# A change to a kernel

A Trainium2 kernel in Tile. Each change is traced through the code before it is run; then its result is given, and at the end why.

## The inputs

From the reference program:

~~~python
D_MODEL = 1024
BATCH = 1
SEQ = 512
DEPTH = 2
HEAD_DIM = 64
ATTN_WIDTH = D_MODEL // 2
CONV_WIDTH = D_MODEL - ATTN_WIDTH
N_ATTN_HEADS = ATTN_WIDTH // HEAD_DIM
N_CONV_GROUPS = CONV_WIDTH // HEAD_DIM
IN_PROJ_WIDTH = 3 * ATTN_WIDTH + 3 * CONV_WIDTH
CONV_K = 3
ROPE_DIM = HEAD_DIM // 4
ROPE_THETA = 500000.0
DILATED_BRANCHES = ((128, 1), (512, 4), (2048, 16))
FFN_HIDDEN = ((8 * D_MODEL // 3 + 255) // 256) * 256
RMS_EPS = 1e-6
NEG_INF = -1e30
kernel_name = "hybrid_dilated_attn_shortconv_encoder"
_drawn_inputs = setup_inputs
def setup_inputs(seed: int = 0) -> dict:
    key = jax.random.key(seed)
    ks = jax.random.split(key, 16)
    f32 = jnp.float32
    def gain(k, shape):
        return 1.0 + 0.02 * jax.random.normal(k, shape, f32)
    x = jax.random.normal(ks[0], (BATCH, SEQ, D_MODEL), f32)
    offsets = jax.random.randint(ks[1], (BATCH, 1), 0, 1024, dtype=jnp.int32)
    positions = (jnp.arange(SEQ, dtype=jnp.int32)[None, :] + offsets).astype(jnp.int32)
    return {
        "x": x,
        "positions": positions,
        "pre_mix_norm": gain(ks[2], (DEPTH, D_MODEL)),
        "w_in": jax.random.normal(ks[3], (DEPTH, D_MODEL, IN_PROJ_WIDTH), f32) * D_MODEL ** -0.5,
        "conv_w": jax.random.normal(ks[4], (DEPTH, CONV_K, CONV_WIDTH), f32) * CONV_K ** -0.5,
        "attn_out_norm": gain(ks[5], (DEPTH, ATTN_WIDTH)),
        "conv_out_norm": gain(ks[6], (DEPTH, CONV_WIDTH)),
        "w_out": jax.random.normal(ks[7], (DEPTH, D_MODEL, D_MODEL), f32) * D_MODEL ** -0.5,
        "post_mix_norm": gain(ks[8], (DEPTH, D_MODEL)),
        "pre_ffn_norm": gain(ks[9], (DEPTH, D_MODEL)),
        "w_gate_up": jax.random.normal(ks[10], (DEPTH, D_MODEL, 2 * FFN_HIDDEN), f32) * D_MODEL ** -0.5,
        "w_down": jax.random.normal(ks[11], (DEPTH, FFN_HIDDEN, D_MODEL), f32) * FFN_HIDDEN ** -0.5,
        "post_ffn_norm": gain(ks[12], (DEPTH, D_MODEL)),
    }
def setup_inputs(seed=0):
    import zlib
    import numpy as np
    out = dict(_drawn_inputs(seed))
    spreads = {}
    factors = {'attn_out_norm': 3.064, 'conv_out_norm': 3.359, 'post_ffn_norm': 3.426}
    for name, (base, spread) in spreads.items():
        noise = np.random.default_rng([zlib.crc32(name.encode()), seed]).standard_normal(out[name].shape)
        drawn = base * np.exp(spread * noise) if base else spread * noise
        out[name] = __import__('jax').numpy.asarray(drawn.astype(out[name].dtype))
    for name, factor in factors.items():
        out[name] = (out[name] * factor).astype(out[name].dtype)
    return out
~~~

## The kernel

This version passes the check below. Lines that stand in the diff are not repeated here, as marked.

~~~python
from contextlib import ExitStack
import numpy as np
import concourse.bass as bass
import concourse.tile as tile
from concourse import mybir
from concourse._compat import with_exitstack
from concourse.masks import make_identity
F32 = mybir.dt.float32
F32R = mybir.dt.float32r
I32 = mybir.dt.int32
AF = mybir.ActivationFunctionType
ALU = mybir.AluOpType
PSUM = bass.MemoryType.PSUM
P = 128
S = 512
D = 1024
DEPTH = 2
NT = S // P
KT = D // P
FFN = 2816
# ... lines 21 to 29 stand in the diff
    rest = two_pi
    for _ in range(2):
        m, e = np.frexp(rest)
        p = np.ldexp(np.floor(np.ldexp(m, 11)), int(e) - 11)
        parts.append(float(p))
        rest -= p
    parts.append(float(np.float32(rest)))
    return parts
@with_exitstack
def encoder(ctx: ExitStack, tc: tile.TileContext, x, pos, freqs, mask, cols, rows, w, out):
    nc = tc.nc
    cpool = ctx.enter_context(tc.tile_pool(name="cpool", bufs=1))
    sb = ctx.enter_context(tc.tile_pool(name="sb", bufs=1))
    ps = ctx.enter_context(tc.tile_pool(name="ps", bufs=1, space=PSUM))
    uid = [0]
    def nm(base):
        uid[0] += 1
        return f"{base}_{uid[0]}"
    def big(shape, dt=F32):
        return sb.tile(shape, dt, tag="big", bufs=12, name=nm("big"))
    def tmp(shape, dt=F32):
        return sb.tile(shape, dt, tag="tmp", bufs=4, name=nm("tmp"))
    def mid(shape, dt=F32):
# ... lines 53 to 60 stand in the diff
        nc.sync.dma_start(xt, x[t * P:(t + 1) * P, :])
        x_sb.append(xt)
    def load_row(l, i):
        g = sb.tile([P, D], F32, tag="gain", bufs=2, name=nm("gain"))
        nc.scalar.dma_start(g, rows[l, i].partition_broadcast(P))
        return g
    gain0 = load_row(0, 0)
    ident = cpool.tile([P, P], F32, tag="ident", name="ident")
    make_identity(nc, ident)
    col_sb = cpool.tile([P, DEPTH, 20], F32, tag="cols", name="col_sb")
    nc.scalar.dma_start(col_sb, cols)
    pos_sb = cpool.tile([P, NT], I32, tag="pos", name="pos_sb")
    nc.scalar.dma_start(pos_sb, pos)
    frq_sb = cpool.tile([P, 8], F32, tag="frq", name="frq_sb")
    nc.scalar.dma_start(frq_sb, freqs.partition_broadcast(P))
    mask_sb = cpool.tile([P, 896], F32, tag="mask", name="mask_sb")
# ... lines 77 to 96 stand in the diff
        nc.tensor.matmul(o, sl, mh, start=False, stop=stop)
    def rsqrt_mean(s0, s1, n, k):
        v = small(k)
        if s1 is None:
            nc.vector.tensor_scalar(v, s0, n * EPS, None, op0=ALU.add)
        else:
            nc.vector.tensor_scalar(v, s0, s1, n * EPS, op0=ALU.add, op1=ALU.add)
        yi = small(k, I32)
        nc.vector.tensor_scalar(yi, v.bitcast(I32), 1, None, op0=ALU.logical_shift_right)
        y = small(k)
        nc.vector.tensor_scalar(y.bitcast(I32), yi, -1.0, float(0x5F3759DF), op0=ALU.mult, op1=ALU.add)
        for it in range(3):
            f = float(n) ** 0.5 if it == 2 else 1.0
            t = small(k)
            if k == 1:
                nc.vector.scalar_tensor_tensor(t, y, v, y, op0=ALU.mult, op1=ALU.mult)
            else:
                nc.vector.tensor_mul(t, y, y)
                nc.vector.tensor_mul(t, t, v)
            nc.vector.tensor_scalar(t, t, -0.5 * f, 1.5 * f, op0=ALU.mult, op1=ALU.add)
            y2 = small(k)
            nc.vector.tensor_mul(y2, y, t)
# ... lines 119 to 133 stand in the diff
            hi = hT[0][g][:, :, t * P:(t + 1) * P]
# ... lines 135 to 155 stand in the diff
        for t in range(NT):
            nc.vector.tensor_scalar(ang[:, t, :], frq_sb, posf[:, t:t + 1], None, op0=ALU.mult)
        a = ang.rearrange("p t f -> p (t f)")
        k = small(32)
        kc = small(32)
        nc.vector.tensor_scalar(k, a, float(1.0 / (2 * np.pi)), MAGIC, op0=ALU.mult, op1=ALU.add)
        nc.vector.tensor_scalar(k, k, -MAGIC, None, op0=ALU.add)
        nc.vector.tensor_scalar(kc, k, 1.0 / 2048.0, MAGIC, op0=ALU.mult, op1=ALU.add)
        nc.vector.tensor_scalar(kc, kc, -MAGIC, 2048.0, op0=ALU.add, op1=ALU.mult)
        nc.vector.tensor_sub(k, k, kc)
        parts = _pi_parts()
        for c in parts:
            for kk in (kc, k):
                nc.vector.scalar_tensor_tensor(a, kk, -c, a, op0=ALU.mult, op1=ALU.add)
        nc.vector.tensor_scalar(k, a, float(1.0 / (2 * np.pi)), MAGIC, op0=ALU.mult, op1=ALU.add)
        nc.vector.tensor_scalar(k, k, -MAGIC, None, op0=ALU.add)
        for c in parts:
# ... lines 173 to 185 stand in the diff
            nc.gpsimd.memset(nat, 1.0 - which)
            src = sn if which else cs
            for hd in range(2):
                lo8 = nat[:, :, hd * 64:hd * 64 + 8]
                hi8 = nat[:, :, hd * 64 + 8:hd * 64 + 16]
                if which:
                    nc.vector.tensor_scalar(lo8, src, -1.0, None, op0=ALU.mult)
# ... lines 193 to 199 stand in the diff
            nc.scalar.copy(tab, b)
            tabs.append(tab)
        return tabs
    SWAP = [(i + 8) % 16 if i < 16 else i for i in range(32)]
    def rope_split(acc, tabs, hi, lo):
        a = tmp([P, S])
        s = tmp([P, S])
        nc.vector.tensor_mul(a, acc, tabs[0])
        nc.vector.stream_shuffle(s, acc, SWAP)
        nc.vector.tensor_mul(s, s, tabs[1])
# ... lines 210 to 249 stand in the diff
        nc.scalar.activation(hi, src, AF.Copy, scale=gcol)
        nc.vector.scalar_tensor_tensor(lo, src, gcol, hi.bitcast(F32), op0=ALU.mult, op1=ALU.subtract)
        if idx == 0:
            nc.scalar.activation(sq, src, AF.Square)
        else:
# ... lines 255 to 260 stand in the diff
        nc.vector.tensor_mul(z, c, u)
        y = tmp([P, S])
        nc.vector.tensor_scalar(y, z, tap[:, 1:2], None, op0=ALU.mult)
        nc.vector.scalar_tensor_tensor(y[:, 1:], z[:, :S - 1], tap[:, 0:1], y[:, 1:], op0=ALU.mult, op1=ALU.add)
# ... lines 265 to 314 stand in the diff
                    held["u", i] = t
                else:
# ... lines 317 to 371 stand in the diff
            return acth[m // 2][:, m % 2, 0, :], acth[m // 2][:, m % 2, 1, :]
        def split(m, src):
# ... lines 374 to 383 stand in the diff
                nc.vector.tensor_mul(sg, accs[1], sg)
                split(m, sg)
            else:
# ... lines 387 to 444 stand in the diff
    for l in range(DEPTH):
        wi = w_in[l].reshape(KT, P, 3072)
# ... lines 447 to 456 stand in the diff
            order += [1536 + i * P, 2560 + i * P, 2048 + i * P]
        for k in range(6):
            chunks.append(two(order[2 * k], order[2 * k + 1]))
        wo = w_out[l].reshape(2, 4, P, 2, 512)
        for f in range(2):
            for c in range(2):
                chunks.append(wo[c, :, :, f, :].transpose(1, 0, 2).reshape(P, 2048))
        wg = w_gate_up[l].reshape(KT, P, 2, MT, P)
        for m in range(MT):
            chunks.append(wg[:, :, :, m, :].transpose(1, 0, 2, 3).reshape(P, 2048))
        wd = w_down[l].reshape(MT, P, 2, 512).transpose(2, 0, 1, 3).reshape(2 * MT, P, 512)
        for c in range(11):
            chunks.append(wd[4 * c:4 * c + 4].transpose(1, 0, 2).reshape(P, 2048))
        for c in chunks:
            out[n] = c
            n += 1
    return out
def _columns(attn_out_norm, conv_out_norm, conv_w):
    out = np.empty((P, DEPTH, 20), np.float32)
    for l in range(DEPTH):
        out[:, l, C_ATT:C_ATT + 4] = attn_out_norm[l].reshape(4, P).T
        out[:, l, C_CNV:C_CNV + 4] = conv_out_norm[l].reshape(4, P).T
        out[:, l, C_TAP:C_TAP + 12] = conv_w[l].reshape(3, 4, P).transpose(2, 1, 0).reshape(P, 12)
    return out
def _mask_table():
    d = np.arange(896)[None, :] - 384 - np.arange(P)[:, None]
    a = np.abs(d)
    c = (a <= 64).astype(int) + ((a <= 256) & (d % 4 == 0)) + (d % 16 == 0)
    t = np.full(d.shape, -1e30)
    t[c > 0] = 8.0 * np.log(c[c > 0])
    return t.astype(np.float32)
def kernel(**inputs):
    import concourse.bacc as _bacc
    from concourse.bass_utils import run_bass_kernel_spmd as _run
    a = {k: np.ascontiguousarray(np.asarray(v)) for k, v in inputs.items()}
    arrays = {
        "in_x": a["x"].reshape(S, D),
        "in_pos": np.ascontiguousarray(a["positions"].reshape(NT, P).T),
        "in_freqs": np.power(np.float32(500000.0), -np.arange(0, 16, 2, dtype=np.float32) / np.float32(16)),
        "in_mask": _mask_table(),
        "in_cols": _columns(a["attn_out_norm"], a["conv_out_norm"], a["conv_w"]),
        "in_rows": np.stack([a["pre_mix_norm"], a["post_mix_norm"], a["pre_ffn_norm"], a["post_ffn_norm"]], axis=1),
        "in_w": _weight_chunks(a["w_in"], a["w_out"], a["w_gate_up"], a["w_down"]),
    }
    nc = _bacc.Bacc("TRN2", target_bir_lowering=False, num_devices=1)
    args = [nc.dram_tensor(k, v.shape, mybir.dt.from_np(v.dtype), kind="ExternalInput").ap() for k, v in arrays.items()]
    args.append(nc.dram_tensor("out_0_dram", (S, D), F32, kind="ExternalOutput").ap())
    with tile.TileContext(nc) as tc:
        encoder(tc, *args)
    r = _run(nc, [arrays], core_ids=[0])
    return r.results[0]["out_0_dram"].reshape(1, S, D)
~~~

## The check

Each version is built for the chip and then run in the instruction-level simulator with its race detector on. The run must end, and the outputs must be finite and agree with the reference within bounds. A version can fail by a data race, a semaphore race, a deadlock, NaN or inf, wrong values, a read of memory that it has not written, or a refusal by the build. The simulator fills memory that was never written with NaN and refuses most reads of bytes that still belong to an earlier tile. Tile gives a tile its slot at its first write; tiles of one tag take their slots in the order in which the code first writes them, while other ready work may be reordered; a deadlock over slots is found when the kernel is built.

## Change 1, to the kernel above

~~~diff
--- before.py
+++ after.py
@@ -21,9 +21,11 @@
 MT = FFN // P
 NCHUNK = 49
 EPS = 1e-6
-NCOL = 36
 MAGIC = 12582912.0
 C_ATT, C_CNV, C_TAP = 0, 4, 8
+RAW_AHEAD, LOOK, WBUFS = 1, 3, 4
+NDIRECT = 6
+PACE = (1,)
 def _pi_parts():
     two_pi = 2.0 * np.pi
     parts = []
@@ -53,8 +55,8 @@
         return sb.tile(shape, dt, tag="mid", bufs=3, name=nm("mid"))
     def small(n, dt=F32):
         return sb.tile([P, n], dt, tag="small", bufs=24, name=nm("small"))
-    def bank(tag="acc", shape=(P, 512)):
-        return ps.tile(list(shape), F32, tag=tag, bufs=5 if tag == "acc" else 3, name=nm(tag))
+    def bank(tag):
+        return ps.tile([P, 512], F32, tag=tag, bufs={"acc": 4, "att": 3, "pv": 1}[tag], name=nm(tag))
     x_sb = []
     for t in range(NT):
         xt = cpool.tile([P, D], F32, tag=f"x{t}", name=f"x{t}")
@@ -77,20 +79,28 @@
     nc.scalar.dma_start(mask_sb, mask)
     ones = cpool.tile([P, 2], F32, tag="ones", name="ones")
     nc.gpsimd.memset(ones, 1.0)
-    class Halves:
-        pass
-    def load_chunk(l, c):
-        raw = sb.tile([P, 2048], F32, tag="raw", bufs=2, name=nm("raw"))
-        nc.sync.dma_start(raw, w[l * NCHUNK + c])
-        res = []
-        for h in range(2):
-            hi = sb.tile([P, 1024], F32R, tag="wh", bufs=4, name=nm("wh"))
-            lo = sb.tile([P, 1024], F32R, tag="wl", bufs=4, name=nm("wl"))
-            src = raw[:, h * 1024:(h + 1) * 1024]
-            nc.scalar.copy(hi, src)
-            nc.vector.tensor_sub(lo, src, hi.bitcast(F32))
-            res.append((hi, lo))
-        return res
+    raws = {}
+    halves = {}
+    def split_half(i):
+        if i >= 2 * DEPTH * NCHUNK or i in halves:
+            return
+        n = i // 2
+        for c in range(n, min(n + RAW_AHEAD, DEPTH * NCHUNK - 1) + 1):
+            if c not in raws:
+                raws[c] = sb.tile([P, 2048], F32, tag="raw", bufs=RAW_AHEAD + 1, name=nm("raw"))
+                nc.sync.dma_start(raws[c], w[c])
+        src = raws[n][:, (i % 2) * 1024:(i % 2) * 1024 + 1024]
+        hi = sb.tile([P, 1024], F32R, tag="wh", bufs=WBUFS, name=nm("wh"))
+        lo = sb.tile([P, 1024], F32R, tag="wl", bufs=WBUFS, name=nm("wl"))
+        nc.scalar.copy(hi, src)
+        nc.vector.tensor_sub(lo, src, hi.bitcast(F32))
+        halves[i] = (hi, lo)
+    def take(n, h, keep=None):
+        i = 2 * n + h
+        keep = i if keep is None else keep
+        for k in range(i, min(i + LOOK, keep + WBUFS - 1) + 1):
+            split_half(k)
+        return halves[i]
     def mm3(o, sh, sl, mh, ml, start, stop):
         nc.tensor.matmul(o, sh, mh, start=start, stop=False)
         nc.tensor.matmul(o, sh, ml, start=False, stop=False)
@@ -119,15 +129,17 @@
             y = y2
         return y
     def new_hT():
-        return ([big([P, 4, S], F32R) for _ in range(2)], [big([P, 4, S], F32R) for _ in range(2)])
-    def norm_tile(t, gain, hT):
+        return [[big([P, 4, S], F32R) for _ in range(2)] for _ in range(2)]
+    def normed(t, gain):
         h = mid([P, D])
         ss = small(1)
         nc.scalar.activation(h, x_sb[t], AF.Square, accum_out=ss)
         r = rsqrt_mean(ss, None, D, 1)
         nc.vector.scalar_tensor_tensor(h, x_sb[t], r, gain, op0=ALU.mult, op1=ALU.mult)
+        return h
+    def transposed(t, h, hT, tag):
         for g in range(2):
-            b = bank("aux")
+            b = bank(tag)
             for k in range(4):
                 nc.tensor.transpose(b[:, k * P:(k + 1) * P], h[:, (4 * g + k) * P:(4 * g + k + 1) * P], ident)
             b4 = b.rearrange("p (k t) -> p k t", k=4)
@@ -135,21 +147,20 @@
             lo = hT[1][g][:, :, t * P:(t + 1) * P]
             nc.scalar.copy(hi, b4)
             nc.vector.tensor_sub(lo, b4, hi.bitcast(F32))
-    def stat_w(halves, kt, kper, width, off):
-        hi, lo = halves[kt // kper]
-        b = (kt % kper) * width + off
-        return hi[:, b:b + P], lo[:, b:b + P]
-    def proj_pair(halves, hT, cuts=((0, S),)):
-        accs = [bank(), bank()]
-        for (c0, c1) in cuts:
-            for kt in range(KT):
-                for m in range(2):
-                    sh, sl = stat_w(halves, kt, 4, 256, m * P)
-                    mh = hT[0][kt // 4][:, kt % 4, c0:c1]
-                    ml = hT[1][kt // 4][:, kt % 4, c0:c1]
-                    mm3(accs[m][:, c0:c1], sh, sl, mh, ml, kt == 0, kt == KT - 1)
+    def pair_part(n, accs, hT, c0, c1, step=None, keep=None):
+        for kt in range(KT):
+            hi, lo = take(n, kt // 4, keep)
+            for m in range(2):
+                b = (kt % 4) * 256 + m * P
+                mm3(accs[m][:, c0:c1], hi[:, b:b + P], lo[:, b:b + P], hT[0][kt // 4][:, kt % 4, c0:c1],
+                    hT[1][kt // 4][:, kt % 4, c0:c1], kt == 0, kt == KT - 1)
+            if step is not None:
+                step()
+    def pair_full(n, hT, step=None):
+        accs = [bank("acc"), bank("acc")]
+        pair_part(n, accs, hT, 0, S, step)
         return accs
-    def rotary_tables():
+    def rotary_values():
         posf = small(NT)
         nc.vector.tensor_copy(posf, pos_sb)
         ang = cpool.tile([P, NT, 8], F32, tag="ang", name="ang")
@@ -173,13 +184,14 @@
             nc.vector.scalar_tensor_tensor(a, k, -c, a, op0=ALU.mult, op1=ALU.add)
         lim = 3.1415925
         nc.vector.tensor_scalar(a, a, lim, -lim, op0=ALU.min, op1=ALU.max)
-        r = ang
         sn = cpool.tile([P, NT, 8], F32, tag="sn", name="sn")
         cs = cpool.tile([P, NT, 8], F32, tag="cs", name="cs")
-        nc.scalar.activation(sn, r, AF.Sin)
+        nc.scalar.activation(sn, ang, AF.Sin)
         nc.vector.scalar_tensor_tensor(a, a, -1.0, a, op0=ALU.mult, op1=ALU.max)
         nc.vector.tensor_scalar(a, a, -1.0, float(np.pi / 2), op0=ALU.mult, op1=ALU.add)
-        nc.scalar.activation(cs, r, AF.Sin)
+        nc.scalar.activation(cs, ang, AF.Sin)
+        return cs, sn
+    def rotary_tables(cs, sn):
         tabs = []
         for which in range(2):
             nat = mid([P, NT, P])
@@ -193,7 +205,7 @@
                 else:
                     nc.vector.tensor_copy(lo8, src)
                 nc.vector.tensor_copy(hi8, src)
-            b = bank("aux")
+            b = bank("att")
             for t in range(NT):
                 nc.tensor.transpose(b[:, t * P:(t + 1) * P], nat[:, t, :], ident)
             tab = cpool.tile([P, S], F32, tag=f"rot{which}", name=f"rot{which}")
@@ -210,40 +222,6 @@
         nc.vector.tensor_add(a, a, s)
         nc.scalar.copy(hi, a)
         nc.vector.tensor_sub(lo, a, hi.bitcast(F32))
-    def attention(pair, qk, V, merged, l, sq):
-        o = bank()
-        for half in range(2):
-            PT = [mid([P, NT, 2 * P]) for _ in range(2)]
-            for qi in range(2):
-                qt = 2 * half + qi
-                q0 = qt * P
-                for hd in range(2):
-                    r = slice(hd * 64, hd * 64 + 64)
-                    sc = bank("aux")
-                    mm3(sc, qk[r, 0, q0:q0 + P], qk[r, 1, q0:q0 + P], qk[r, 2, :], qk[r, 3, :], True, True)
-                    sm = tmp([P, S])
-                    mx = small(1)
-                    off = 384 - P * qt
-                    nc.vector.tensor_tensor_reduce(sm, sc, mask_sb[:, off:off + S], 1.0, -3e38,
-                                                   op0=ALU.add, op1=ALU.max, accum_out=mx)
-                    nm_ = small(1)
-                    nc.vector.tensor_scalar(nm_, mx, -0.125, None, op0=ALU.mult)
-                    den = small(1)
-                    nc.scalar.activation(sm, sm, AF.Exp, bias=nm_, scale=0.125, accum_out=den)
-                    rden = small(1)
-                    nc.vector.reciprocal(rden, den)
-                    nc.vector.tensor_scalar(sm, sm, rden, None, op0=ALU.mult)
-                    tp = bank("aux")
-                    for k in range(NT):
-                        nc.tensor.transpose(tp[:, k * P:(k + 1) * P], sm[:, k * P:(k + 1) * P], ident)
-                    dst = PT[hd][:, :, qi * P:(qi + 1) * P]
-                    nc.scalar.copy(dst, tp.rearrange("p (k q) -> p k q", k=NT))
-            for k in range(NT):
-                for hd in range(2):
-                    hc = (2 * pair + hd) * 64
-                    nc.tensor.matmul(o[hd * 64:hd * 64 + 64, half * 256:half * 256 + 256],
-                                     V[:, k, hc:hc + 64], PT[hd][:, k, :], start=k == 0, stop=k == NT - 1)
-        finish_merged(o, pair, col_sb[:, l, C_ATT + pair:C_ATT + pair + 1], merged, pair, sq)
     def finish_merged(src, idx, gcol, merged, kt, sq):
         hi = merged[kt // 2][:, kt % 2, 0, :]
         lo = merged[kt // 2][:, kt % 2, 1, :]
@@ -255,6 +233,70 @@
             t = tmp([P, S])
             nc.scalar.activation(t, src, AF.Square)
             nc.gpsimd.tensor_add(sq, sq, t)
+    def attention(l, qks, V, merged, sq):
+        state = {"tail": None}
+        def scores(pair, qt, hd):
+            r = slice(hd * 64, hd * 64 + 64)
+            qk = qks[pair]
+            q0 = qt * P
+            sc = bank("att")
+            mm3(sc, qk[r, 0, q0:q0 + P], qk[r, 1, q0:q0 + P], qk[r, 2, :], qk[r, 3, :], True, True)
+            sm = tmp([P, S])
+            mx = small(1)
+            off = 384 - P * qt
+            nc.vector.tensor_tensor_reduce(sm, sc, mask_sb[:, off:off + S], 1.0, -3e38,
+                                           op0=ALU.add, op1=ALU.max, accum_out=mx)
+            neg = small(1)
+            nc.vector.tensor_scalar(neg, mx, -0.125, None, op0=ALU.mult)
+            den = small(1)
+            nc.scalar.activation(sm, sm, AF.Exp, bias=neg, scale=0.125, accum_out=den)
+            rden = small(1)
+            nc.vector.reciprocal(rden, den)
+            nc.vector.tensor_scalar(sm, sm, rden, None, op0=ALU.mult)
+            return sm
+        def turned(sm, dst):
+            tp = bank("att")
+            for k in range(NT):
+                nc.tensor.transpose(tp[:, k * P:(k + 1) * P], sm[:, k * P:(k + 1) * P], ident)
+            nc.scalar.copy(dst, tp.rearrange("p (k q) -> p k q", k=NT))
+        def weighted(pair, half, PT, o):
+            for k in range(NT):
+                for hd in range(2):
+                    hc = (2 * pair + hd) * 64
+                    nc.tensor.matmul(o[hd * 64:hd * 64 + 64, half * 256:half * 256 + 256],
+                                     V[:, k, hc:hc + 64], PT[hd][:, k, :], start=k == 0, stop=k == NT - 1)
+            if half == 1:
+                finish_merged(o, pair, col_sb[:, l, C_ATT + pair:C_ATT + pair + 1], merged, pair, sq)
+        waiting = []
+        o = None
+        for pair in range(4):
+            for half in range(2):
+                PT = None
+                for qi in range(2):
+                    for hd in range(2):
+                        sm = scores(pair, 2 * half + qi, hd)
+                        yield
+                        if len(waiting) >= 1:
+                            waiting.pop(0)()
+                            yield
+                        if PT is None:
+                            PT = [mid([P, NT, 2 * P]) for _ in range(2)]
+                            if half == 0:
+                                o = bank("pv")
+                        def stage(sm=sm, dst=PT[hd][:, :, qi * P:(qi + 1) * P], last=qi == 1 and hd == 1,
+                                  a=(pair, half, PT, o)):
+                            turned(sm, dst)
+                            if last:
+                                state["tail"] = a
+                        waiting.append(stage)
+                        if state["tail"] is not None and not (qi == 0 and hd == 0):
+                            weighted(*state["tail"])
+                            state["tail"] = None
+                            yield
+        while waiting:
+            waiting.pop(0)()
+            yield
+        weighted(*state["tail"])
     def conv_tile(i, u, b, c, merged, l, sq):
         tap = col_sb[:, l, C_TAP + 3 * i:C_TAP + 3 * i + 3]
         z = tmp([P, S])
@@ -265,50 +307,61 @@
         nc.vector.scalar_tensor_tensor(y[:, :S - 1], z[:, 1:], tap[:, 2:3], y[:, :S - 1], op0=ALU.mult, op1=ALU.add)
         nc.vector.tensor_mul(y, y, b)
         finish_merged(y, i, col_sb[:, l, C_CNV + i:C_CNV + i + 1], merged, 4 + i, sq)
-    def row_scales(sq):
-        b = bank("aux")
+    def row_scales(sq, tag):
+        b = bank(tag)
         for t in range(NT):
             nc.tensor.matmul(b[:, 2 * t:2 * t + 2], sq[:, t * P:(t + 1) * P], ones, start=True, stop=True)
         s = small(8)
         nc.vector.tensor_copy(s, b[:, 0:8])
         return rsqrt_mean(s, None, 512, 8)
-    def layer(l, hT, gain_next):
-        tabs = tables
-        first = l == 0
-        qks = [None] * 4
-        def qk_chunk(j, cuts=((0, S),)):
-            accs = proj_pair(load_chunk(l, chunk_qk[j]), hT, cuts)
-            qk = big([P, 4, S], F32R)
-            rope_split(accs[0], tabs, qk[:, 0, :], qk[:, 1, :])
-            rope_split(accs[1], tabs, qk[:, 2, :], qk[:, 3, :])
-            qks[j] = qk
-        chunk_qk = [0, 3, 4, 5]
-        merged = None
-        qk_chunk(0)
-        vacc = [bank() for _ in range(NT)]
-        for c in range(2):
-            halves = load_chunk(l, 1 + c)
-            for k in range(4):
-                kt = 4 * c + k
-                mh, ml = (z[:, (k % 2) * 512:(k % 2) * 512 + 512] for z in halves[k // 2])
-                for t in range(NT):
-                    sh = hT[0][c][:, k, t * P:(t + 1) * P]
-                    sl = hT[1][c][:, k, t * P:(t + 1) * P]
-                    mm3(vacc[t], sh, sl, mh, ml, kt == 0, kt == KT - 1)
+    def in_proj_attention(l, hT, h, tables):
+        base = l * NCHUNK
         V = big([P, NT, S])
         for t in range(NT):
-            nc.scalar.copy(V[:, t, :], vacc[t])
-        merged = [big([P, 2, 2, S], F32R) for _ in range(4)]
+            for i in (t, t + 1):
+                if i < NT and h[i] is not None and (i == t or h[0] is None):
+                    transposed(i, h[i], hT, "acc")
+                    h[i] = None
+            acc = bank("acc")
+            for kt in range(KT):
+                hi, lo = take(base + kt // 4, (kt % 4) // 2, 2 * base if t < NT - 1 else None)
+                c = (kt % 2) * 512
+                mm3(acc, hT[0][kt // 4][:, kt % 4, t * P:(t + 1) * P], hT[1][kt // 4][:, kt % 4, t * P:(t + 1) * P],
+                    hi[:, c:c + 512], lo[:, c:c + 512], kt == 0, kt == KT - 1)
+            nc.scalar.copy(V[:, t, :], acc)
+        if tables is None:
+            tables = rotary_tables(*rotary_values())
+        qks = [None] * 4
+        merged = [None] * 4
         sq_a = sb.tile([P, S], F32, tag="sqa", bufs=1, name=nm("sqa"))
         sq_c = sb.tile([P, S], F32, tag="sqc", bufs=1, name=nm("sqc"))
-        usb = [None] * 4
-        order = [("u", 0), ("c", 0), ("b", 0), ("u", 1), ("c", 1), ("b", 1),
-                 ("u", 2), ("c", 2), ("b", 2), ("u", 3), ("c", 3), ("b", 3)]
+        att = attention(l, qks, V, merged, sq_a)
+        count = [0]
+        def advance():
+            for _ in range(PACE[count[0] % len(PACE)]):
+                next(att, None)
+            count[0] += 1
+        for j in range(4):
+            if j == 1:
+                merged[0:2] = [big([P, 2, 2, S], F32R) for _ in range(2)]
+            seen = [0]
+            def step():
+                seen[0] += 1
+                if j > 1 or (j == 1 and seen[0] > 4):
+                    advance()
+            accs = pair_full(base + 2 + j, hT, step)
+            qk = big([P, 4, S], F32R)
+            rope_split(accs[0], tables, qk[:, 0, :], qk[:, 1, :])
+            rope_split(accs[1], tables, qk[:, 2, :], qk[:, 3, :])
+            qks[j] = qk
+        merged[2:4] = [big([P, 2, 2, S], F32R) for _ in range(2)]
+        kinds = ["u", "c", "b"] * 4
         held = {}
-        def conv_chunk(n):
-            accs = proj_pair(load_chunk(l, 6 + n), hT)
+        for n in range(6):
+            accs = pair_full(base + 6 + n, hT, advance)
             for m in range(2):
-                kind, i = order[2 * n + m]
+                i, kind = divmod(2 * n + m, 3)
+                kind = "ucb"[kind]
                 if kind == "u":
                     t = sb.tile([P, S], F32, tag="u", bufs=2, name=nm("u"))
                     nc.scalar.copy(t, accs[m])
@@ -317,55 +370,58 @@
                     held[kind, i] = accs[m]
                 if kind == "b":
                     conv_tile(i, held["u", i], held["b", i], held["c", i], merged, l, sq_c)
-        attention(0, qks[0], V, merged, l, sq_a)
-        for j in range(1, 4):
-            qk_chunk(j)
-            attention(j, qks[j], V, merged, l, sq_a)
-        for n in range(6):
-            conv_chunk(n)
+        for _ in att:
+            pass
+        return merged, sq_a, sq_c, tables
+    def out_proj(l, merged, sq_a, sq_c):
+        base = l * NCHUNK + 12
         gpost = load_row(l, 1)
         gffn = load_row(l, 2)
-        rs_a = row_scales(sq_a)
-        rs_c = row_scales(sq_c)
         mix = [big([P, 2, D]) for _ in range(2)]
         ssq = [small(2) for _ in range(NT)]
-        hT2 = None
-        for f in range(2):
-            ha = load_chunk(l, 12 + 2 * f)
-            hc = load_chunk(l, 13 + 2 * f)
-            if f == 1:
-                hT2 = new_hT()
-            accs = [[None, None] for _ in range(NT)]
-            def part(t, which):
-                acc = bank()
-                for k in range(4):
-                    kt = 4 * which + k
-                    mh, ml = (z[:, (k % 2) * 512:(k % 2) * 512 + 512] for z in (ha, hc)[which][k // 2])
-                    st = merged[kt // 2]
-                    sh = st[:, kt % 2, 0, t * P:(t + 1) * P]
-                    sl = st[:, kt % 2, 1, t * P:(t + 1) * P]
-                    mm3(acc, sh, sl, mh, ml, k == 0, k == 3)
-                return acc
-            for t in range(NT):
-                m = mix[t // 2][:, t % 2, f * 512:f * 512 + 512]
-                a = part(t, 0)
-                nc.scalar.activation(m, a, AF.Copy, scale=rs_a[:, 2 * t:2 * t + 1])
-                c = part(t, 1)
-                nc.vector.scalar_tensor_tensor(m, c, rs_c[:, 2 * t:2 * t + 1], m, op0=ALU.mult, op1=ALU.add)
-                j = tmp([P, S])
-                nc.scalar.activation(j, m, AF.Square, accum_out=ssq[t][:, f:f + 1])
-                nc.gpsimd.tensor_mul(m, m, gpost[:, f * 512:f * 512 + 512])
-                if f == 1:
-                    r = rsqrt_mean(ssq[t][:, 0:1], ssq[t][:, 1:2], D, 1)
-                    nc.vector.scalar_tensor_tensor(x_sb[t], mix[t // 2][:, t % 2, :], r, x_sb[t],
-                                                   op0=ALU.mult, op1=ALU.add)
-                    norm_tile(t, gffn, hT2)
+        hT = None
+        hs = [None] * NT
+        def part(t, f, which, tag):
+            acc = bank(tag)
+            for k in range(4):
+                kt = 4 * which + k
+                hi, lo = take(base + 2 * f + which, k // 2, 2 * (base + 2 * f + (which if f == 0 else 0)) if t < NT - 1 else None)
+                c = (k % 2) * 512
+                st = merged[kt // 2]
+                mm3(acc, st[:, kt % 2, 0, t * P:(t + 1) * P], st[:, kt % 2, 1, t * P:(t + 1) * P],
+                    hi[:, c:c + 512], lo[:, c:c + 512], k == 0, k == 3)
+            return acc
+        a = [part(0, 0, 0, "acc"), part(1, 0, 0, "acc")]
+        rs_a = row_scales(sq_a, "att")
+        a += [part(t, 0, 0, "acc") for t in (2, 3)]
+        rs_c = row_scales(sq_c, "att")
+        def evac(t, f, a, c):
+            m = mix[t // 2][:, t % 2, f * 512:f * 512 + 512]
+            nc.scalar.activation(m, a, AF.Copy, scale=rs_a[:, 2 * t:2 * t + 1])
+            nc.vector.scalar_tensor_tensor(m, c, rs_c[:, 2 * t:2 * t + 1], m, op0=ALU.mult, op1=ALU.add)
+            j = tmp([P, S])
+            nc.scalar.activation(j, m, AF.Square, accum_out=ssq[t][:, f:f + 1])
+            nc.gpsimd.tensor_mul(m, m, gpost[:, f * 512:f * 512 + 512])
+        for t in range(NT):
+            evac(t, 0, a[t], part(t, 0, 1, "att"))
+        hT = new_hT()
+        for t in range(NT):
+            a = part(t, 1, 0, "att")
+            c = part(t, 1, 1, "att")
+            if t >= 2:
+                transposed(t - 2, hs[t - 2], hT, "acc")
+            evac(t, 1, a, c)
+            r = rsqrt_mean(ssq[t][:, 0:1], ssq[t][:, 1:2], D, 1)
+            nc.vector.scalar_tensor_tensor(x_sb[t], mix[t // 2][:, t % 2, :], r, x_sb[t],
+                                           op0=ALU.mult, op1=ALU.add)
+            hs[t] = normed(t, gffn)
+        return hT, hs
+    def feed_forward(l, hT, hs):
+        base = l * NCHUNK + 16
         gpost = load_row(l, 3)
         gnext = load_row(l + 1, 0) if l + 1 < DEPTH else None
-        NDIRECT = 6
-        act = []
         acth = [None] * (MT // 2)
-        raw = [None] * 6
+        stage = {}
         def act_dst(m):
             if acth[m // 2] is None:
                 acth[m // 2] = big([P, 2, 2, S], F32R)
@@ -374,10 +430,7 @@
             hi, lo = act_dst(m)
             nc.scalar.copy(hi, src)
             nc.vector.tensor_sub(lo, src, hi.bitcast(F32))
-        stage = {}
-        for m in range(MT):
-            cuts = ((0, S),)
-            accs = proj_pair(load_chunk(l, 16 + m), hT2, cuts)
+        def gated(m, accs):
             sg = tmp([P, S])
             nc.scalar.activation(sg, accs[0], AF.Silu)
             if m < NDIRECT:
@@ -387,58 +440,83 @@
                 q, i = divmod(m - NDIRECT, 4)
                 if i == 0:
                     stage[q] = big([P, 4, S])
-                a = stage[q][:, i, :]
-                nc.vector.tensor_mul(a, accs[1], sg)
-        for m in range(NDIRECT, MT):
-            q, i = divmod(m - NDIRECT, 4)
-            split(m, stage[q][:, i, :])
+                nc.vector.tensor_mul(stage[q][:, i, :], accs[1], sg)
+        g0 = [bank("acc"), bank("acc")]
+        pair_part(base, g0, hT, 0, 256, keep=2 * base)
+        transposed(2, hs[2], hT, "att")
+        pair_part(base, g0, hT, 256, 384, keep=2 * base)
+        g1 = [bank("acc"), bank("acc")]
+        pair_part(base + 1, g1, hT, 0, 256, keep=2 * base)
+        transposed(3, hs[3], hT, "att")
+        pair_part(base, g0, hT, 384, 512)
+        gated(0, g0)
+        pair_part(base + 1, g1, hT, 256, 512)
+        gated(1, g1)
+        for m in range(2, MT):
+            gated(m, pair_full(base + m, hT))
+        dbase = l * NCHUNK + 38
         fx = [None, None]
         ssq = [small(2) for _ in range(NT)]
-        wd = {}
-        def wdown(u):
-            c = u // 4
-            if c not in wd:
-                wd[c] = load_chunk(l, 38 + c)
-            k = u % 4
-            return (z[:, (k % 2) * 512:(k % 2) * 512 + 512] for z in wd[c][k // 2])
-        hT3 = None
+        hT = None
+        hs = [None] * NT
+        done = set()
+        def down(f, m, t, acc, keep=None):
+            if m >= NDIRECT and m not in done:
+                q, i = divmod(m - NDIRECT, 4)
+                split(m, stage[q][:, i, :])
+            done.add(m)
+            u = f * MT + m
+            wh, wl = take(dbase + u // 4, (u % 4) // 2, keep)
+            c = (u % 2) * 512
+            hi, lo = act_dst(m)
+            mm3(acc, hi[:, t * P:(t + 1) * P], lo[:, t * P:(t + 1) * P], wh[:, c:c + 512], wl[:, c:c + 512],
+                m == 0, m == MT - 1)
+        def evac(f, t, acc):
+            j = tmp([P, S])
+            nc.scalar.activation(j, acc, AF.Square, accum_out=ssq[t][:, f:f + 1])
+            nc.vector.tensor_mul(fx[f][:, t, :], acc, gpost[:, f * 512:f * 512 + 512])
         for f in range(2):
-            accs = [bank() for _ in range(NT)]
+            accs = [bank("acc") for _ in range(NT)] if f == 0 else [bank(g) for g in ("att", "att", "att", "pv")]
             fx[f] = big([P, NT, 512])
-            def step(m, t, mh, ml):
-                hi, lo = act_dst(m)
-                mm3(accs[t], hi[:, t * P:(t + 1) * P], lo[:, t * P:(t + 1) * P], mh, ml, m == 0, m == MT - 1)
-            nk = MT if f == 0 else MT - 8
-            for m in range(nk):
-                mh, ml = wdown(f * MT + m)
+            tail = 4 if f == 0 else 8
+            for m in range(MT - tail):
+                if f == 0:
+                    for k in range(m, min(m + 4, MT)):
+                        if k >= NDIRECT and k not in done:
+                            q, i = divmod(k - NDIRECT, 4)
+                            split(k, stage[q][:, i, :])
+                            done.add(k)
                 for t in range(NT):
-                    step(m, t, mh, ml)
+                    down(f, m, t, accs[t])
             if f == 1 and gnext is not None:
-                hT3 = new_hT()
+                hT = new_hT()
             for t in range(NT):
-                for m in range(nk, MT):
-                    mh, ml = wdown(f * MT + m)
-                    step(m, t, mh, ml)
-                y = fx[f][:, t, :]
-                j = tmp([P, S])
-                nc.scalar.activation(j, accs[t], AF.Square, accum_out=ssq[t][:, f:f + 1])
-                nc.vector.tensor_mul(y, accs[t], gpost[:, f * 512:f * 512 + 512])
+                for m in range(MT - tail, MT):
+                    down(f, m, t, accs[t], 2 * dbase + (f * MT + MT - tail) // 2 if t < NT - 1 else None)
+                if f == 1 and gnext is not None and t >= 2:
+                    transposed(t - 2, hs[t - 2], hT, "acc")
+                    hs[t - 2] = None
+                evac(f, t, accs[t])
                 if f == 1:
                     r = rsqrt_mean(ssq[t][:, 0:1], ssq[t][:, 1:2], D, 1)
                     for g in range(2):
                         xs = x_sb[t][:, g * 512:g * 512 + 512]
                         nc.vector.scalar_tensor_tensor(xs, fx[g][:, t, :], r, xs, op0=ALU.mult, op1=ALU.add)
                     if gnext is not None:
-                        norm_tile(t, gnext, hT3)
+                        hs[t] = normed(t, gnext)
                     else:
                         nc.scalar.dma_start(out[t * P:(t + 1) * P, :], x_sb[t])
-        return hT3
-    hT = new_hT()
-    for t in range(NT):
-        norm_tile(t, gain0, hT)
-    tables = rotary_tables()
-    for l in range(DEPTH):
-        hT = layer(l, hT, None)
+        return hT, hs
+    with tc.manual_schedule():
+        for i in range(LOOK):
+            split_half(i)
+        hs = [normed(t, gain0) for t in range(NT)]
+        hT = new_hT()
+        tables = None
+        for l in range(DEPTH):
+            merged, sq_a, sq_c, tables = in_proj_attention(l, hT, hs, tables)
+            hT, hs = out_proj(l, merged, sq_a, sq_c)
+            hT, hs = feed_forward(l, hT, hs)
 def _weight_chunks(w_in, w_out, w_gate_up, w_down):
     out = np.empty((DEPTH * NCHUNK, P, 2048), np.float32)
     n = 0
@@ -447,10 +525,10 @@
         def two(a, b):
             c = np.stack([wi[:, :, a:a + P], wi[:, :, b:b + P]], axis=2)
             return c.transpose(1, 0, 2, 3).reshape(P, 2048)
-        chunks = [two(0, 512)]
+        chunks = []
         for c in range(2):
             chunks.append(wi[4 * c:4 * c + 4, :, 1024:1536].transpose(1, 0, 2).reshape(P, 2048))
-        for j in range(1, 4):
+        for j in range(4):
             chunks.append(two(j * P, 512 + j * P))
         order = []
         for i in range(4):
~~~

### Trace

1. Hunks in diff order.
- Constants: `NCOL` goes; `RAW_AHEAD, LOOK, WBUFS = 1, 3, 4`, `NDIRECT`, `PACE` arrive.
- `bank(tag)`: PSUM tags become acc 4, att 3, pv 1.
- `load_chunk` becomes `split_half`/`take` (tags raw, wh, wl; `w[c]`).
- `norm_tile` splits into `normed` (tag mid) and `transposed`; `proj_pair` becomes `pair_part`/`pair_full` with column cuts and a `step` hook.
- `rotary_tables` splits in two.
- `attention` becomes a generator (tags att, pv, tmp, mid).
- `layer` becomes `in_proj_attention`, `out_proj`, `feed_forward` (tag big, 12 slots), run under `tc.manual_schedule()`.
- `_weight_chunks`: the V chunks now precede all four qk chunks.

2. Chunk numbering. The host emits V at 0–1, qk at 2–5, conv at 6–11, w_out at 12–15, gate/up at 16–37, down at 38–48, 49 in all. The readers use `base + kt // 4`, `base + 2 + j`, `base + 6 + n`, `+ 12`, `+ 16` and `+ 38`. Conv order is u, c, b per i on the host; `divmod(2 * n + m, 3)` over "ucb" gives u0 c0, b0 u1, c1 b1. These agree.

3. Weight slots: can a half be evicted while still needed? `take` splits up to `min(i + LOOK, keep + WBUFS - 1)`, so at most four halves from `keep` exist.
- V, t=0..2: keep 2·base, halves 0–3 stay. At t=3, kt=2 asks for half 4, which replaces half 0, last read at t=3, kt=1.
- out_proj f=1: keep is 2·(base+2); four halves stay to t=3.
- FFN start: `g0` and `g1` use halves 0–3 under keep 2·base; the 384..512 pass of `g0` requests half 4 at kt=4, after half 0's last read.
- Down f=0 tail: m 18–21, halves 9–10, keep 9. Down f=1 tail: u 36–43, halves 18–21, keep 18: exactly four.
- The end: `i >= 2 * DEPTH * NCHUNK` returns; raw is clipped at chunk 97.
Raw has two slots. Chunk n+1 loads at the first half of n, after both halves of n−1 were split. No half is read after eviction.

4. PSUM totals 4+3+1 = 8 banks. Conv holds c0 plus two accs, 3 of 4 acc. `a` in out_proj holds four acc while `part(t, 0, 1, "att")` and the row scales use att. `g0`, `g1` hold four acc while transposes use att. Down f=1 holds att×3 and pv while transposes use acc. Every holder's evacuation is written before the next request that needs its slot.

5. Cut columns: does the start of columns 256..384 in `g0` spoil columns 0..256? The Trainium skill on PSUM says the flag clears bits over the bank, not data. The 0..256 group had finished at kt=7, so its data stays. `hT` columns 0..256 come from `transposed(0)` and `(1)` in out_proj; tiles 2 and 3 are transposed before their cuts. In `weighted`, the two heads are in different quadrants and half 1 starts after half 0's k=3.

6. Big slots, 8 KiB each, 12.
- in_proj: hT 4, V 1, qk 4, merged 4 would be 13. merged[3] is first written at n=4 (b2). Advances by then exceed 4+8+8+32=52; a pair takes about 18, so qk0 and qk1 are finished. It fits.
- out_proj: merged 4, mix 2, hT 4 = 10.
- Gate/up: hT 4, acth 3, stage 4 = 11.
- Down f=0: acth[10] is written at k=20 while stage 3 lives: 12. Then `split(21)` frees stage 3 and fx[0] takes its place: 12 again.
- Down f=1: fx[1] would be the 13th, but it is first written after m 0..13 passed for all t, releasing acth 0–6. Then 4+2+4 hT = 10.

7. tmp, four slots. Two `sm` tiles may be live at a yield (one waiting, one just scored). Rope adds a and s: 4. Conv adds z and y: 4; t in `finish_merged` takes z's slot, whose readers all precede it.

8. mid, three slots, attention. A half's last stage sets the tail at item (0,0) of the next half, where `weighted` is skipped. At (0,1) stage (0,0) writes the new PT[0], a third tile, then `weighted` frees the old two. New PT[1] is written at (1,0). Never four.

9. mid, initial: `hs = [normed(t, gain0) for t in range(NT)]` writes four tiles with three slots, before any `transposed`. Is this a cycle? The fourth `nc.scalar.activation(h, ...)` waits for the release of h0, meaning eight PE transposes in `transposed(0, ...)`. Those need h0 (written earlier on DVE), ident, and two of four acc banks. They have no predecessor on PE and need no ACT or DVE work behind normed(3); their evacuations queue behind it, but the transposes do not wait for those. With engine-wise order kept there is no cycle. If `manual_schedule` forced one global order, this would be a build deadlock; the printed lines do not say so. The engines being separate streams favours progress.

10. The later norms keep the limit: in out_proj and down, `transposed(t - 2, ...)` precedes `normed(t)`, so at most two or three are live. Layer 1 receives hs[0], hs[1] as None; t=1 transposes 2 and t=2 transposes 3, each before its V matmul. Layer 0: t=0 does 0 and 1, t=1 does 2, t=2 does 3.

11. Attention data. The first advance is at j=1, after kt=4, with `qks[0]` set and merged[0:2] bound. About 12 advances have passed by the end of j=2 and 20 by the end of j=3; pair 1 begins near 18, when `qks[1]` is set; pair 2 begins near 35, in conv. `for _ in att` drains the rest before sq_a is read. sq is first written at idx 0 and then added to. merged[2:4] is bound before conv.

12. Gain slots, 2: each new row's slot was last read earlier in the code (`normed(3)` or the gpsimd multiply). f=0 splits lead by three; `done` prevents a second split, and 21 is split inside `down`.

13. Weighing: indices, weight windows, PSUM and big slots all close. The riskiest new access is the fourth initial `normed`, closed by `transposed(0, ...)` on PE depending on nothing behind the blocked activation. The remaining doubt is how strictly `manual_schedule` orders across engines, which would give a deadlock. The forecast is a pass.

Verdict before the run: it passes the check (chance of passing: 72 in 100).

### Result

The version passed the check.

## Why change 1 passed

A near version deadlocked:

~~~text
DeadlockException: Deadlock detected!
Tile wh_68_255 (needed by I-257, InstTensorCopy from kernel.py::95) is waiting for a slot of tag 'wh' of pool 'sb' (bufs=4); all of that tag's slots are held by wh_4_95, wh_65_243, wh_6_99, wh_9_105.
Tile raw_72_275 (needed by I-276, InstDMACopy from kernel.py::91) is waiting for a slot of tag 'raw' of pool 'sb' (bufs=2); all of that tag's slots are held by raw_67_253, raw_8_103.
Tile acc_78_328 (needed by I-329, InstMatmult from kernel.py::143) is waiting for a slot of tag 'acc' of pool 'ps' (bufs=4); all of that tag's slots are held by acc_64_242, acc_75_288, acc_76_295, acc_77_302.
[cut]
~~~

From that version to this one (the hunks that bear on the fault; 6 others are left out):

~~~diff
--- before.py
+++ after.py
@@ -96,7 +96,8 @@
         nc.vector.tensor_sub(lo, src, hi.bitcast(F32))
         halves[i] = (hi, lo)
-    def take(n, h):
+    def take(n, h, keep=None):
         i = 2 * n + h
-        for k in range(i, i + LOOK + 1):
+        keep = i if keep is None else keep
+        for k in range(i, min(i + LOOK, keep + WBUFS - 1) + 1):
             split_half(k)
         return halves[i]
@@ -324,5 +325,5 @@
             acc = bank("acc")
             for kt in range(KT):
-                hi, lo = take(base + kt // 4, (kt % 4) // 2)
+                hi, lo = take(base + kt // 4, (kt % 4) // 2, 2 * base if t < NT - 1 else None)
                 c = (kt % 2) * 512
                 mm3(acc, hT[0][kt // 4][:, kt % 4, t * P:(t + 1) * P], hT[1][kt // 4][:, kt % 4, t * P:(t + 1) * P],
~~~

The place where the near version broke is the V loop. Every `t` re-reads halves 0–3, while `take` also splits ahead into four `wh` slots. The line that keeps it right is `for k in range(i, min(i + LOOK, keep + WBUFS - 1) + 1):`, with `2 * base if t < NT - 1 else None` passed as `keep`. For `t` 0–2 the window stops at half 3; half 4 is first split at `t` = 3, `kt` = 2, after half 0's last read.

The near version ran to `i + LOOK`, so at `t` = 0, `kt` = 2 it asked for half 4. By name count, `wh_4`, `wh_6`, `wh_9` are halves 0–2, `wh_65` is half 3 and `wh_68_255` is half 4. Its `nc.scalar.copy(hi, src)` waits for half 0, which later `t` still read. Those need `acc` banks and `hT` pieces whose ScalarE evacuations, including `nc.scalar.copy(V[:, t, :], acc)`, are written after that copy. `tc.manual_schedule()` keeps ScalarE's instructions in the order written; the slot wait comes from the message. By the same count `acc_78` is the first bank of `transposed(3)` at `t` = 2 and needs the slot of `acc_64`, the `t` = 0 sum, so that wait is a link of the cycle; the `raw_72` wait, for chunk 4, is a consequence. The build found this cycle, so nothing reached a chip.

The trace in hindsight. The forecast was right. Step 3 decided it: it tested the very window that the near version lacks, and put half 4 at `t` = 3, `kt` = 2. One detail is incomplete: step 12 names `normed(3)` or the gpsimd multiply as the last reader of each reused gain slot, but layer 1's first `gpost` takes the slot of layer 0's row 3, last read by `nc.vector.tensor_mul(fx[f][:, t, :], acc, ...)` in the down `evac`; that read is also earlier in the code, so the step's conclusion stands. Recounted and holding: the down tails at halves 9–10 and 18–21, the eight banks, the `big` peaks, 52 advances before n=4, and pair 2 starting near advance 35. Step 9 rested on a guess about `manual_schedule`; the pass settles that four initial `normed` tiles in three `mid` slots build. Step 13 ranked that place riskiest, while the near run shows the weight window as a place that did break. Behaviour on a chip is not run.

To carry over. When a prefetch fills a fixed pool ahead of a loop that re-reads the same tiles on each outer trip, check that the look-ahead stops at the oldest tile still to be read plus the slot count minus one until the last trip, and check what queues behind the blocked fill.
